# Projection stage: the low part of the first token weight block moves from GpSimd to the Vector engine, and the rotary product is formed in PSUM

A Trainium2 kernel in raw Bass, reviewed for correctness before it was run.

## The reference

~~~python
import jax, jax.numpy as jnp
from jax import lax
import numpy as np
D_MODEL = 1024
BATCH = 1
SEQ = 2048
DEPTH = 1
DEC_BATCH = 8
DEC_SEQ = 8
PAST_LEN = 4096
PAGE_SIZE = 128
HD = 64
N_ATT_HEADS = D_MODEL // 128
ATT_WIDTH = N_ATT_HEADS * HD
MLSTM_HEADS = 4
MLSTM_WIDTH = D_MODEL - ATT_WIDTH
MLSTM_HD = MLSTM_WIDTH // MLSTM_HEADS
ROT_DIM = HD // 4
ROPE_THETA = 500000.0
DILATED = ((128, 1), (512, 4), (2048, 16))
MAX_WINDOW = 2048
BLOCK = 128
CONV_W = 4
CHUNK = 128
D_FF = 4 * D_MODEL
EPS = 1e-6
IN_SIZES = (ATT_WIDTH, ATT_WIDTH, ATT_WIDTH, 2 * MLSTM_WIDTH, MLSTM_WIDTH, MLSTM_WIDTH, 2 * MLSTM_HEADS)
IN_COLS = sum(IN_SIZES)
IN_SPLITS = tuple(int(s) for s in np.cumsum(IN_SIZES)[:-1])
kernel_name = 'dilated_swa_mlstm_hybrid_step'
def rms_norm(x, g):
    xf = x.astype(jnp.float32)
    y = xf * lax.rsqrt(jnp.mean(xf * xf, axis=-1, keepdims=True) + EPS)
    return (y * g.astype(jnp.float32)).astype(x.dtype)
def rotary(x, pos):
    half = ROT_DIM // 2
    inv_freq = ROPE_THETA ** (-jnp.arange(half, dtype=jnp.float32) / half)
    ang = pos.astype(jnp.float32)[:, None] * inv_freq[None, :]
    cos = jnp.cos(ang)[None, :, None, :]
    sin = jnp.sin(ang)[None, :, None, :]
    x1 = x[..., :half].astype(jnp.float32)
    x2 = x[..., half:ROT_DIM].astype(jnp.float32)
    rot = jnp.concatenate([x1 * cos - x2 * sin, x2 * cos + x1 * sin], axis=-1).astype(x.dtype)
    return jnp.concatenate([rot, x[..., ROT_DIM:]], axis=-1)
def from_blocks(x, B, S, dil):
    L = S // dil
    rest = x.shape[3:]
    x = x.reshape((B, dil, -1) + rest)[:, :, :L]
    perm = (0, 2, 1) + tuple(range(3, x.ndim))
    return x.transpose(perm).reshape((B, S) + rest)
def banded_residue_attention(q, k, v, window, dil):
    B, S, H, Dh = q.shape
    L = S // dil
    nb = -(-L // BLOCK)
    Lp = nb * BLOCK
    sub_w = window // dil
    def to_blocks(x):
        x = x.reshape(B, L, dil, H, Dh).transpose(0, 2, 1, 3, 4).reshape(B * dil, L, H, Dh)
        x = jnp.pad(x, ((0, 0), (0, Lp - L), (0, 0), (0, 0)))
        return x.reshape(B * dil, nb, BLOCK, H, Dh)
    def with_prev(x):
        prev = jnp.pad(x[:, :-1], ((0, 0), (1, 0), (0, 0), (0, 0), (0, 0)))
        return jnp.concatenate([prev, x], axis=2)
    qb = to_blocks(q)
    kk = with_prev(to_blocks(k))
    vv = with_prev(to_blocks(v))
    s = jnp.einsum('bnqhd,bnkhd->bnhqk', qb, kk, preferred_element_type=jnp.float32)
    qi = jnp.arange(BLOCK)
    ki = jnp.arange(2 * BLOCK) - BLOCK
    rel = qi[:, None] - ki[None, :]
    start = jnp.arange(nb) * BLOCK
    valid = ((rel >= 0) & (rel <= sub_w))[None] & ((start[:, None, None] + ki[None, None, :]) >= 0)
    s = jnp.where(valid[None, :, None], s, -jnp.inf)
    mx = jnp.max(s, axis=-1, keepdims=True)
    p = jnp.exp(s - mx)
    den = jnp.sum(p, axis=-1)
    o = jnp.einsum('bnhqk,bnkhd->bnqhd', p.astype(v.dtype), vv, preferred_element_type=jnp.float32)
    o = o / jnp.swapaxes(den, 2, 3)[..., None]
    lse = jnp.swapaxes(mx[..., 0] + jnp.log(den), 2, 3)
    return from_blocks(o, B, S, dil), from_blocks(lse, B, S, dil)
def combine_by_denominator(outs, lses):
    w = jax.nn.softmax(jnp.stack(lses, 0), axis=0)
    return jnp.einsum('gbth,gbthd->bthd', w, jnp.stack(outs, 0))
def dilated_attention_prompt(q, k, v):
    outs, lses = [], []
    for window, dil in DILATED:
        o, lse = banded_residue_attention(q, k, v, window, dil)
        outs.append(o)
        lses.append(lse)
    return combine_by_denominator(outs, lses)
def dilated_attention_sample(q, kc, vc):
    B, T, H, Dh = q.shape
    W = kc.shape[1] - T
    ti = jnp.arange(T)
    outs, lses = [], []
    for window, dil in DILATED:
        j = jnp.arange(window // dil + 1)
        idx = W + ti[:, None] - dil * j[None, :]
        valid = idx >= 0
        idx = jnp.maximum(idx, 0)
        kg = kc[:, idx]
        vg = vc[:, idx]
        s = jnp.einsum('bthd,btjhd->bthj', q, kg, preferred_element_type=jnp.float32)
        s = jnp.where(valid[None, :, None, :], s, -jnp.inf)
        mx = jnp.max(s, axis=-1, keepdims=True)
        p = jnp.exp(s - mx)
        den = jnp.sum(p, axis=-1)
        o = jnp.einsum('bthj,btjhd->bthd', p.astype(vc.dtype), vg, preferred_element_type=jnp.float32)
        outs.append(o / den[..., None])
        lses.append(mx[..., 0] + jnp.log(den))
    return combine_by_denominator(outs, lses)
def mlstm_chunkwise(q, k, v, ig, lf, C0, n0, m0, chunk):
    B, T, H, D = q.shape
    nc = T // chunk
    to_c4 = lambda x: x.reshape(B, nc, chunk, H, D).transpose(1, 0, 3, 2, 4)
    to_c3 = lambda x: x.reshape(B, nc, chunk, H).transpose(1, 0, 3, 2)
    causal = jnp.tril(jnp.ones((chunk, chunk), dtype=bool))
    def step(carry, inp):
        C, n, m = carry
        qc, kc, vc, igc, lfc = inp
        b = jnp.cumsum(lfc, axis=-1)
        a = b + m[..., None]
        Dm = b[..., :, None] - b[..., None, :] + igc[..., None, :]
        Dm = jnp.where(causal, Dm, -jnp.inf)
        mt = jnp.maximum(a, jnp.max(Dm, axis=-1))
        w_inter = jnp.exp(a - mt)
        Wm = jnp.exp(Dm - mt[..., None])
        sc = jnp.einsum('bhtd,bhsd->bhts', qc, kc) * Wm
        num = w_inter[..., None] * jnp.einsum('bhtd,bhde->bhte', qc, C) + jnp.einsum('bhts,bhse->bhte', sc, vc)
        den = w_inter * jnp.einsum('bhtd,bhd->bht', qc, n) + jnp.sum(sc, axis=-1)
        h = num / jnp.maximum(jnp.abs(den), jnp.exp(-mt))[..., None]
        mT = mt[..., -1]
        wT_inter = jnp.exp(a[..., -1] - mT)
        wT = jnp.exp(b[..., -1:] - b + igc - mT[..., None])
        C_new = wT_inter[..., None, None] * C + jnp.einsum('bhs,bhsd,bhse->bhde', wT, kc, vc)
        n_new = wT_inter[..., None] * n + jnp.einsum('bhs,bhsd->bhd', wT, kc)
        return (C_new, n_new, mT), h
    (C1, n1, m1), hs = lax.scan(step, (C0, n0, m0), (to_c4(q), to_c4(k), to_c4(v), to_c3(ig), to_c3(lf)))
    h = hs.transpose(1, 0, 3, 2, 4).reshape(B, T, H, D)
    return h, C1, n1, m1
def mixer_block(h, pos, past, w_in, b_gate, w_conv, b_conv, mh_norm_g, w_out):
    B, T, _ = h.shape
    f32 = jnp.float32
    proj = jnp.einsum('btd,dc->btc', h, w_in)
    qa, ka, va, qk_raw, vb, ob, gates = jnp.split(proj, IN_SPLITS, axis=-1)
    qa = rotary(qa.reshape(B, T, N_ATT_HEADS, HD), pos) * (HD ** -0.5)
    ka = rotary(ka.reshape(B, T, N_ATT_HEADS, HD), pos)
    va = va.reshape(B, T, N_ATT_HEADS, HD)
    if past is None:
        att = dilated_attention_prompt(qa, ka, va)
        n_keep = min(MAX_WINDOW, T)
        new_k, new_v = ka[:, T - n_keep:], va[:, T - n_keep:]
        conv_buf = jnp.zeros((B, CONV_W - 1, 2 * MLSTM_WIDTH), h.dtype)
        C0 = jnp.zeros((B, MLSTM_HEADS, MLSTM_HD, MLSTM_HD), f32)
        n0 = jnp.zeros((B, MLSTM_HEADS, MLSTM_HD), f32)
        m0 = jnp.zeros((B, MLSTM_HEADS), f32)
        chunk = CHUNK if T % CHUNK == 0 else T
    else:
        win_k, win_v, conv_buf, C0, n0, m0 = past
        kc = jnp.concatenate([win_k.astype(ka.dtype), ka], axis=1)
        vc = jnp.concatenate([win_v.astype(va.dtype), va], axis=1)
        att = dilated_attention_sample(qa, kc, vc)
        n_keep = win_k.shape[1]
        new_k, new_v = kc[:, -n_keep:], vc[:, -n_keep:]
        C0, n0, m0 = C0.astype(f32), n0.astype(f32), m0.astype(f32)
        chunk = T
    xp = jnp.concatenate([conv_buf.astype(h.dtype), qk_raw], axis=1)
    conv = b_conv + sum(xp[:, w:w + T] * w_conv[w] for w in range(CONV_W))
    new_conv = xp[:, T:]
    qb, kb = jnp.split(jax.nn.silu(conv), 2, axis=-1)
    qb = qb.reshape(B, T, MLSTM_HEADS, MLSTM_HD).astype(f32)
    kb = kb.reshape(B, T, MLSTM_HEADS, MLSTM_HD).astype(f32) * (MLSTM_HD ** -0.5)
    vb = vb.reshape(B, T, MLSTM_HEADS, MLSTM_HD).astype(f32)
    ig, fg = jnp.split((gates + b_gate).astype(f32), 2, axis=-1)
    lf = jax.nn.log_sigmoid(fg)
    hb, C1, n1, m1 = mlstm_chunkwise(qb, kb, vb, ig, lf, C0, n0, m0, chunk)
    hb = hb * lax.rsqrt(jnp.mean(hb * hb, axis=-1, keepdims=True) + EPS)
    hb = hb * mh_norm_g.reshape(MLSTM_HEADS, MLSTM_HD).astype(f32)
    hb = hb * jax.nn.sigmoid(ob.reshape(B, T, MLSTM_HEADS, MLSTM_HD).astype(f32))
    mix = jnp.concatenate([att.reshape(B, T, ATT_WIDTH).astype(h.dtype), hb.reshape(B, T, MLSTM_WIDTH).astype(h.dtype)], axis=-1)
    out = jnp.einsum('btc,cd->btd', mix, w_out)
    dt = h.dtype
    return out, (new_k, new_v, new_conv, C1.astype(dt), n1.astype(dt), m1.astype(dt))
def sqrelu_mlp(h, w_up, w_down):
    u = jnp.einsum('btd,df->btf', h, w_up)
    return jnp.einsum('btf,fd->btd', jnp.square(jax.nn.relu(u)), w_down)
def setup_inputs(seed: int = 0) -> dict:
    key = jax.random.key(seed)
    ks = jax.random.split(key, 20)
    nrm = jax.random.normal
    wb = min(MAX_WINDOW, PAST_LEN)
    f_bias = jnp.linspace(3.0, 6.0, MLSTM_HEADS, dtype=jnp.float32)[None, :] + 0.1 * nrm(ks[9], (DEPTH, MLSTM_HEADS))
    i_bias = 0.1 * nrm(ks[10], (DEPTH, MLSTM_HEADS))
    return {
        'x_prompt': nrm(ks[0], (BATCH, SEQ, D_MODEL), jnp.float32),
        'x_sample': nrm(ks[1], (DEC_BATCH, DEC_SEQ, D_MODEL), jnp.float32),
        'cache_win_k': nrm(ks[2], (DEPTH, DEC_BATCH, wb, N_ATT_HEADS, HD), jnp.float32),
        'cache_win_v': nrm(ks[3], (DEPTH, DEC_BATCH, wb, N_ATT_HEADS, HD), jnp.float32),
        'state_conv': nrm(ks[4], (DEPTH, DEC_BATCH, CONV_W - 1, 2 * MLSTM_WIDTH), jnp.float32),
        'state_C': 0.2 * nrm(ks[5], (DEPTH, DEC_BATCH, MLSTM_HEADS, MLSTM_HD, MLSTM_HD), jnp.float32),
        'state_n': 0.2 * nrm(ks[6], (DEPTH, DEC_BATCH, MLSTM_HEADS, MLSTM_HD), jnp.float32),
        'state_m': jax.random.uniform(ks[7], (DEPTH, DEC_BATCH, MLSTM_HEADS), jnp.float32, 0.0, 4.0),
        'norm1_g': 1.0 + 0.01 * nrm(ks[8], (DEPTH, D_MODEL)),
        'w_in': nrm(ks[11], (DEPTH, D_MODEL, IN_COLS)) * D_MODEL ** -0.5,
        'b_gate': jnp.concatenate([i_bias, f_bias], axis=-1),
        'w_conv': nrm(ks[12], (DEPTH, CONV_W, 2 * MLSTM_WIDTH)) * CONV_W ** -0.5,
        'b_conv': 0.01 * nrm(ks[13], (DEPTH, 2 * MLSTM_WIDTH)),
        'mh_norm_g': 1.0 + 0.01 * nrm(ks[14], (DEPTH, MLSTM_WIDTH)),
        'w_out': nrm(ks[15], (DEPTH, D_MODEL, D_MODEL)) * D_MODEL ** -0.5,
        'norm2_g': 1.0 + 0.01 * nrm(ks[16], (DEPTH, D_MODEL)),
        'w_up': nrm(ks[17], (DEPTH, D_MODEL, D_FF)) * D_MODEL ** -0.5,
        'w_down': nrm(ks[18], (DEPTH, D_FF, D_MODEL)) * D_FF ** -0.5,
        'norm_f_g': 1.0 + 0.01 * nrm(ks[19], (D_MODEL,)),
    }
def reference(x_prompt, x_sample, cache_win_k, cache_win_v, state_conv, state_C, state_n, state_m,
              norm1_g, w_in, b_gate, w_conv, b_conv, mh_norm_g, w_out, norm2_g, w_up, w_down, norm_f_g):
    pos_p = jnp.arange(x_prompt.shape[1])
    pos_s = PAST_LEN + jnp.arange(x_sample.shape[1])
    hp, hs = x_prompt, x_sample
    st_p, st_s = [], []
    for l in range(DEPTH):
        params = (w_in[l], b_gate[l], w_conv[l], b_conv[l], mh_norm_g[l], w_out[l])
        a_p, sp = mixer_block(rms_norm(hp, norm1_g[l]), pos_p, None, *params)
        past = (cache_win_k[l], cache_win_v[l], state_conv[l], state_C[l], state_n[l], state_m[l])
        a_s, ss = mixer_block(rms_norm(hs, norm1_g[l]), pos_s, past, *params)
        hp = hp + a_p
        hs = hs + a_s
        hp = hp + sqrelu_mlp(rms_norm(hp, norm2_g[l]), w_up[l], w_down[l])
        hs = hs + sqrelu_mlp(rms_norm(hs, norm2_g[l]), w_up[l], w_down[l])
        st_p.append(sp)
        st_s.append(ss)
    y_prompt = rms_norm(hp, norm_f_g)
    y_sample = rms_norm(hs, norm_f_g)
    pk, pv, pconv, pC, pn, pm = (jnp.stack([s[i] for s in st_p], 0) for i in range(6))
    sk, sv, sconv, sC, sn, sm = (jnp.stack([s[i] for s in st_s], 0) for i in range(6))
    return (y_prompt, y_sample, pk, pv, pconv, pC, pn, pm, sk, sv, sconv, sC, sn, sm)
_drawn_inputs = setup_inputs
def setup_inputs(seed=0):
    import zlib
    import numpy as np
    out = dict(_drawn_inputs(seed))
    spreads = {}
    factors = {'norm1_g': 2.942,
     'mh_norm_g': 45.689,
     'norm2_g': 32.355,
     'norm_f_g': 32.677,
     'b_conv': 8.0}
    for name, (base, spread) in spreads.items():
        noise = np.random.default_rng([zlib.crc32(name.encode()), seed]).standard_normal(out[name].shape)
        drawn = base * np.exp(spread * noise) if base else spread * noise
        out[name] = __import__('jax').numpy.asarray(drawn.astype(out[name].dtype))
    for name, factor in factors.items():
        out[name] = (out[name] * factor).astype(out[name].dtype)
    return out
~~~

## The kernel before

This version passed the check below.

Parts that the change does not touch are left out, as marked.

~~~python
import numpy as np
import concourse.bass as bass
from concourse import mybir
from contextlib import ExitStack
F32 = mybir.dt.float32
F32R = mybir.dt.float32r
BF16 = mybir.dt.bfloat16
ALU = mybir.AluOpType
ACT = mybir.ActivationFunctionType
AX = mybir.AxisListType
P = 128
D = 1024
KC = D // P
SEQ = 2048
DEC_B, DEC_T = 8, 8
NS = DEC_B * DEC_T
NT = SEQ + NS
TILES = SEQ // P + 1
ROWS = TILES * P
H, HD = 8, 64
AW = H * HD
ROT = HD // 4
MH, MD = 4, 128
MW = MH * MD
DFF = 4 * D
WB = 2048
EPS = 1e-6
NEG = -1.0e30
NCH = SEQ // P
QK, KK, VK, OB, VB = range(5)
CONVW = 4
FRONT = 3 * KC * 512 + 2 * D + 2 * (4 + 8 * P) + 2 * (8 * P + NS)
SHARED_AT = FRONT
REC_AT = SHARED_AT + 2184
REC = 11680
TOP = REC_AT + REC
LN_EXP = "natural_log_exp_and_others"
class Chain:
# ... lines 39 to 45 left out
    def link(self, ins):
        self.mark(ins)
        self.wait()
    def loop(self, trips, per):
        return _ChainLoop(self, trips, per)
class _ChainLoop:
# ... lines 52 to 65 left out
class Norm:
# ... lines 67 to 98 left out
    def pe_turn(self, pe, T, s, first):
        pe.wait_ge(self.xn_ready, T + 1)
        if not first:
            pe.wait_ge(self.lo_ready, T - 1)
        for k in range(KC):
            last = self.nc.tensor.transpose(self.tr[2 * s + k // 4][:, (k % 4) * P:(k % 4 + 1) * P],
                                            self.xn[:, s, k * P:(k + 1) * P], self.ident[:])
        last.then_inc(self.turned, 1)
    def act_hi(self, act, T, s, col):
        act.wait_ge(self.turned, T + 1)
        for half in range(2):
            last = self.nc.scalar.activation(self.hi[:, 4 * half:4 * half + 4, bass.ds(col, P)],
                                             self.tr[2 * s + half][:].rearrange("p (k c) -> p k c", k=4), ACT.Copy)
        last.then_inc(self.hi_ready, 1)
    def dve_lo(self, dve, T, s, col):
        dve.wait_ge(self.hi_ready, T + 1)
        for half in range(2):
            last = self.nc.vector.tensor_tensor(
                self.lo[:, 4 * half:4 * half + 4, bass.ds(col, P)],
                self.tr[2 * s + half][:].rearrange("p (k c) -> p k c", k=4),
                self.hi[:, 4 * half:4 * half + 4, bass.ds(col, P)].bitcast(F32), ALU.subtract)
        last.then_inc(self.lo_ready, 1)
    def sync_group(self, sp, n, between=None):
        for t in range(2):
            self.load(sp, t, t, True)
        if between:
            between()
        with sp.Fori(1, n // 2) as i:
            for j in range(2):
                self.load(sp, 2 * i + j, j, False)
    def act_group(self, act, n, between=None):
        self.act_stats(act, 0, 0, 0, True)
        self.act_stats(act, 1, 1, 0, True)
# ... lines 132 to 136 left out
        full = (n - 3) // 2
        with act.Fori(1, full + 1) as i:
            for j in range(2):
                self.act_stats(act, 2 * i + j + 1, (j + 1) % 2, i + (j + 1) // 2, False)
# ... lines 141 to 145 left out
    def dve_group(self, dve, chain, n):
        self.dve_scale(dve, chain, 0, 0)
        full = (n - 1) // 2
        with chain.loop(full, 8) as i:
            for j in range(2):
                self.dve_scale(dve, chain, 2 * i + j + 1, (j + 1) % 2)
# ... lines 152 to 173 left out
def project(K):
    nc, sem = K.nc, K.sem
    GT0, GN = (0, 8), (8, 9)
    SPLIT = 8 * P
    W = KC * 512
    RAW_AT = 3 * W + 2 * D
    ACC_AT = RAW_AT + 2 * (4 + SPLIT)
    with ExitStack() as ctx:
        def sb(name, shape, dt=F32):
            return ctx.enter_context(nc.sbuf_tensor("p1_" + name, shape, dt))
        hT_hi = sb("hT_hi", [P, KC, 9 * P], F32R)
        hT_lo = sb("hT_lo", [P, KC, 9 * P], F32R)
        def front(name, at, shape, dt=F32):
            return K.place("p1_" + name, at, shape, dt)
        w_raw = front("w_raw", 0, [P, KC, 512])
        w_hi = [sb("w_hi0", [P, KC, 512], F32R), front("w_hi1", W, [P, KC, 512], F32R)]
        w_lo = [sb("w_lo0", [P, KC, 512], F32R), front("w_lo1", 2 * W, [P, KC, 512], F32R)]
        wq_hi = [w[:].rearrange("p k c -> p (k c)")[:, 0:KC * P].rearrange("p (k c) -> p k c", k=KC) for w in w_hi]
        wq_lo = [w[:].rearrange("p k c -> p (k c)")[:, 0:KC * P].rearrange("p (k c) -> p k c", k=KC) for w in w_lo]
        xb = front("xb", 3 * W, [P, 2, D])
        first_raw, first_hi, first_lo = (front("first_" + n, KC * P * k, [P, KC, P], dt)
                                         for k, (n, dt) in enumerate((("raw", F32), ("hi", F32R), ("lo", F32R))))
        staged = K.place("p1_staged", 0, [P, 2 * NCH, AW])
        wq_raw = xb[:, 1]
        xn = sb("xn", [P, 2, D])
        small = sb("small", [P, 2, 8])
        gain = sb("gain", [P, D])
        stage = sb("stage", [P, 3, AW])
        rot_a = sb("rot_a", [P, 2, H, ROT])
        rot_b = sb("rot_b", [P, 2, H, ROT])
        rot = sb("rot", [P, 2, TILES, 2 * ROT])
        wg_raw = sb("wg_raw", [P, KC, 8])
        wg_hi = sb("wg_hi", [P, KC, 8], F32R)
        wg_lo = sb("wg_lo", [P, KC, 8], F32R)
        bg = sb("bg", [8, 1])
        raw = front("raw", RAW_AT, [P, 2, 3 + SPLIT])
        sraw = sb("sraw", [P, 2, DEC_B, 3 + DEC_T])
        acc = front("acc", ACC_AT, [P, 2, SPLIT + NS])
        sig = xn[:].rearrange("p s d -> p (s d)")[:, 0:SPLIT + NS]
        wcv = sb("wcv", [P, 8, CONVW])
        bcv = sb("bcv", [P, 8])
        ksc = sb("ksc", [P, 8])
        ct = sb("ct", [P, 8, 27])
        stT = sb("stT", [P, 8, 24])
        st24, lastrows = acc[0:24, 0, 0:8 * P], sig[0:27, 0:8 * P]
        bank = [ctx.enter_context(nc.psum_tensor(f"p1_bank{i}", [P, 512], F32)) for i in range(8)]
        ident = K.ident
        wq_in, wt_in, hi_half, lo_half = sem("p1_wq_in"), sem("p1_wt_in"), sem("p1_hi_half"), sem("p1_lo_half")
        gain_in = sem("p1_gain_in")
        const_in, hi_ready, lo_ready = sem("p1_const_in"), sem("p1_w_hi"), sem("p1_w_lo")
        wg_hi_ready, wg_lo_ready = sem("p1_wg_hi"), sem("p1_wg_lo")
        qk_mm, qk_out = sem("p1_qk_mm"), sem("p1_qk_evac")
        tok_mm, tok_ready, gate_mm, gate_ready = sem("p1_tok_mm"), sem("p1_tok_ready"), sem("p1_gate_mm"), sem("p1_gate_ready")
        conv_done, sig_done, conv_out = sem("p1_conv_done"), sem("p1_sig_done"), sem("p1_conv_out")
        stage_out = [sem(f"p1_stage_out{s}") for s in range(3)]
# ... lines 229 to 242 left out
        GB = (2, 3, 6)
        GW = ((512, 512), (512, 256, 256 + NS))
        GC = ((0, 512), (0, 512, 768))
        NPC = (2, 3)
        QB = (0, 16)
        block = ctx.enter_context(nc.Block(no_gpsimd_drain=True))
        @block.sync
        def _(sp):
# ... lines 251 to 265 left out
            for g in range(2):
                if g == 0:
                    norm.sync_group(sp, GN[0], constants)
                else:
                    for T in range(GT0[1], GT0[1] + GN[1]):
                        norm.load(sp, T, T % 2, False)
                        if T == GT0[1] + 1:
                            sp.wait_ge(lo_ready, 13)
                            load_first()
                base = 13 * g
                sp.wait_ge(norm.xn_ready, 8 + 8 * g)
                sp.dma_start(wq_raw, K.w_qk[1]).then_inc(wq_in, 16)
                sp.wait_ge(qk_mm, QB[g] + NPC[g])
                sp.dma_start(w_raw[:], K.w_tok[0]).then_inc(wt_in, 16)
                with sp.Fori(2, 8) as c:
                    sp.wait_ge(lo_ready, c + base)
                    sp.dma_start(wq_raw, K.w_qk[c]).then_inc(wq_in, 16)
                if g == 0:
                    with sp.Fori(1, 5) as b:
                        sp.wait_ge(lo_ready, b + (base + 8))
                        sp.dma_start(w_raw[:], K.w_tok[b]).then_inc(wt_in, 16)
                    continue
                for b in range(1, 5):
                    sp.wait_ge(lo_ready, b + (base + 8))
                    sp.dma_start(w_raw[:], K.w_tok[b]).then_inc(wt_in, 16)
                    if b == 2:
                        for s in range(2):
# ... lines 293 to 303 left out
            tables.sync_sample(sp)
            sp.wait_ge(lo_ready, 26)
            for x in range(8):
                load_tile(x)
# ... lines 308 to 313 left out
        def _(pool):
            nc.gpsimd.memset(ct[:], 0.0).then_inc(tail_zero, 1)
            pool.wait_ge(wg_hi_ready, 1)
            nc.gpsimd.tensor_tensor(wg_lo[:], wg_raw[:], wg_hi[:].bitcast(F32), ALU.subtract).then_inc(wg_lo_ready, 1)
            def lo(E, dst, hi, src):
                pool.wait_ge(hi_ready, E + 1)
                nc.gpsimd.tensor_tensor(dst, src, hi.bitcast(F32), ALU.subtract).then_inc(lo_ready, 1)
            def lo_token(g, b, j):
                for e, (before, after) in enumerate(((hi_half, lo_half), (hi_ready, lo_ready))):
                    pool.wait_ge(before, b + (5 * g + 1 if e == 0 else 13 * g + 9))
                    k = slice(4 * e, 4 * e + 4)
                    nc.gpsimd.tensor_tensor(w_lo[j][:, k], w_raw[:, k], w_hi[j][:, k].bitcast(F32), ALU.subtract).then_inc(after, 1)
            qr = wq_raw.rearrange("p (k c) -> p k c", k=KC)
            for g in range(2):
                base = 13 * g
                lo(base, first_lo[:], first_hi[:], first_raw[:])
                lo(base + 1, wq_lo[1], wq_hi[1], qr)
                with pool.Fori(1, 4) as i:
                    for j in range(2):
                        lo(base + 2 * i + j, wq_lo[j], wq_hi[j], qr)
                if g == 0:
                    with pool.Fori(0, 2) as i:
                        for j in range(2):
                            lo_token(g, 2 * i + j, j)
                else:
                    for b in range(4):
                        lo_token(g, b, b % 2)
                        if b == 1:
                            for s in range(2):
                                pool.wait_ge(acc_out[s], 16 * 8)
                            pool.wait_ge(conv_out, 16)
                            tables.pool(pool)
                lo_token(g, 4, 0)
        @block.scalar
        def _(act):
            def round_first(g):
                act.wait_ge(wq_in, 16 * (8 * g + 1))
                nc.scalar.activation(first_hi[:], first_raw[:], ACT.Copy).then_inc(hi_ready, 1)
            def constants():
                round_first(0)
                act.wait_ge(const_in, 16 * 7)
                nc.scalar.activation(wg_hi[:], wg_raw[:], ACT.Copy).then_inc(wg_hi_ready, 1)
                act.wait_ge(pe_state, 1)
                nc.scalar.activation(stT[:], bank[0][:, 0:8 * 24].rearrange("p (k c) -> p k c", k=8),
                                     ACT.Copy).then_inc(act_state, 1)
            def round_chunk(g, c, j, free=None):
                act.wait_ge(wq_in, 16 * (c + (8 * g + 1)))
                if free:
                    act.wait_ge(*free)
                nc.scalar.activation(wq_hi[j], qr, ACT.Copy).then_inc(hi_ready, 1)
            def round_block(g, b, free):
                act.wait_ge(wt_in, 16 * (b + (5 * g + 1)))
                act.wait_ge(*free)
                for e, done in enumerate((hi_half, hi_ready)):
                    k = slice(4 * e, 4 * e + 4)
                    nc.scalar.activation(w_hi[b % 2][:, k], w_raw[:, k], ACT.Copy).then_inc(done, 1)
            qr = wq_raw.rearrange("p (k c) -> p k c", k=KC)
            def evac(g, c, j, slot_used=True):
# ... lines 372 to 394 left out
            def keep(g, b, t, slot):
                T = GT0[g] + t
                act.wait_ge(tok_ready, 40 * g + b * GN[g] + t + 1)
                if b == OB:
                    nc.scalar.activation(stage[:, slot], stage[:, slot], ACT.Sigmoid).then_inc(gated, 1)
                    act.wait_ge(gated, T + 1)
                dst = K.win[b] if b in (KK, VK) and T < SEQ // P else K.proj[b]
                act.dma_start(dst[T * P:(T + 1) * P, :], stage[:, slot]).then_inc(stage_out[slot], 16)
            def store_gates(g):
                for q, at in enumerate(GC[g]):
                    act.wait_ge(gate_ready, 2 * g + q + 1)
                    w = min(GW[g][q], SPLIT - at)
# ... lines 407 to 414 left out
            for g in range(2):
# ... lines 416 to 428 left out
                squash(g, 1, 1)
                with act.Fori(1, 3) as i:
                    for j in range(2):
                        round_chunk(g, 2 * i + j + 1, 1 - j, (qk_mm, QB[g] + n * (2 * i + j)))
# ... lines 433 to 444 left out
                R = 2 if g == 0 else 3
# ... lines 446 to 465 left out
                for t in range(nn):
# ... lines 467 to 473 left out
                                                 ACT.Copy).then_inc(tail_ev, 1)
                        act.wait_ge(tail_ev, 2)
                        act.dma_start(K.new_conv_prompt, lastrows[0:3, :]).then_inc(tail_out, 16)
                        act.dma_start(K.new_conv_sample, lastrows[3:27, :]).then_inc(tail_out, 16)
                    if g == 0:
                        T = nn + t
                        norm.act_stats(act, T + 1, (T + 1) % 2, (T + 1) // 2, False)
                        norm.act_hi(act, T, T % 2, t * P)
                if g == 0:
                    round_chunk(1, 1, 1, (tok_mm, 32))
                    norm.act_hi(act, 2 * nn, 0, nn * P)
            act.wait_ge(tail_out, 32)
            for s in range(3):
                act.wait_ge(stage_out[s], 16 * (15 + (20 if s < 2 else 0)))
            for s in range(2):
                act.wait_ge(acc_out[s], 16 * 8)
        @block.vector
        def _(dve):
            chain = Chain(dve, dve_own)
            v = nc.vector
            dve.wait_ge(gain_in, 16)
            def conv(g, c, j, stored):
                dve.wait_ge(qk_out, QB[g] + NPC[g] * (c + 1))
                if stored is not None:
                    dve.wait_ge(acc_out[j], 16 * stored)
                views = [(raw[:, j, :], acc[:, j, 0:SPLIT], lambda a, w: a[:, w:w + SPLIT])]
                if g:
                    views.append((sraw[:, j], acc[:, j, SPLIT:SPLIT + NS].rearrange("p (b t) -> p b t", b=DEC_B),
                                  lambda a, w: a[:, :, w:w + DEC_T]))
                cw = [wcv[:, bass.ds(c, 1), w:w + 1].rearrange("p a b -> p (a b)") for w in range(CONVW)]
                cb = bcv[:, bass.ds(c, 1)]
                for src, dst, cut in views:
                    ins = v.tensor_scalar(dst, cut(src, 0), cw[0], cb, ALU.mult, ALU.add)
                chain.link(ins)
                for w in (1, 2, 3):
                    for src, dst, cut in views:
                        ins = v.scalar_tensor_tensor(dst, cut(src, w), cw[w], dst, ALU.mult, ALU.add)
                    if w < 3:
                        chain.link(ins)
                ins.then_inc(conv_done, 1)
                v.tensor_copy(ct[:, bass.ds(c, 1), 0:3].rearrange("p a b -> p (a b)"), raw[:, j, SPLIT:SPLIT + 3])
                if g:
                    v.tensor_copy(ct[:, bass.ds(c, 1), 3:27].rearrange("p a (b w) -> p (a b) w", w=3),
                                  sraw[:, j, :, DEC_T:DEC_T + 3])
                w = SPLIT + (NS if g else 0)
                dve.wait_ge(sig_done, 8 * g + c + 1)
                v.scalar_tensor_tensor(acc[:, j, 0:w], sig[:, 0:w], ksc[:, bass.ds(c, 1)], acc[:, j, 0:w],
                                       ALU.mult, ALU.mult).then_inc(conv_out, 1)
            def tile_out(g, b, j, t, kind):
                R = 2 if g == 0 else 3
                n = GN[g]
                slot, s, T = t % R, (n * j + t + g) % 2, GT0[g] + t
                ev = 40 * g + b * n + t
                dve.wait_ge(tok_mm, ev + 1)
                uses = (20 if g and slot < 2 else 0) + b * (n // R) + t // R
                if not (isinstance(uses, int) and uses == 0):
                    dve.wait_ge(stage_out[slot], 16 * uses)
                ps = bank[2 + s][:].rearrange("p (h d) -> p h d", h=H)
                st = stage[:, slot].rearrange("p (h d) -> p h d", h=H)
                half = ROT // 2
                def tab(lo, hi):
                    a = rot[:, bass.ds(kind, 1), T, lo:hi]
                    return a.broadcast_to([P, H, hi - lo])
                v.tensor_tensor(rot_a[:, s], ps[:, :, 0:ROT], tab(0, ROT), ALU.mult)
                v.tensor_tensor(rot_b[:, s, :, 0:half], ps[:, :, half:ROT], tab(ROT, ROT + half), ALU.mult)
                v.tensor_tensor(rot_b[:, s, :, half:ROT], ps[:, :, 0:half], tab(ROT + half, 2 * ROT), ALU.mult)
                chain.link(v.tensor_copy(stage[:, slot], bank[2 + s][:]))
                v.tensor_tensor(st[:, :, 0:ROT], rot_a[:, s], rot_b[:, s], ALU.add).then_inc(tok_ready, 1)
            for g in range(2):
                n = GN[g]
                if g == 0:
                    norm.dve_group(dve, chain, n)
                    dve.wait_ge(const_in, 16 * 7)
                    dve.wait_ge(pe_state, 1)
                if g:
                    for slot in range(2):
                        dve.wait_ge(stage_out[slot], 16 * 20)
                for q, w in enumerate(GW[g]):
                    dve.wait_ge(gate_mm, 2 * g + q + 1)
                    v.tensor_scalar(stage[0:8, q, 0:w], bank[GB[q]][0:8, 0:w], bg[:, 0:1], None, ALU.add).then_inc(gate_ready, 1)
                if g == 0:
                    dve.wait_ge(tail_zero, 1)
                for c in range(2):
                    conv(g, c, c, 4 if g else None)
                with chain.loop(3, 6) as i:
                    for j in range(2):
                        conv(g, 2 * i + 2 + j, j, i + (4 * g + 1))
                dve.wait_ge(gate_out, 64 if g == 0 else 64 + 128)
                if g == 0:
                    with chain.loop(2, 2 * n) as i:
                        for j in range(2):
                            for t in range(n):
                                tile_out(g, 2 * i + j, j, t, i)
                    norm.dve_scale(dve, chain, n, 0)
                else:
                    for b in range(4):
                        for t in range(n):
                            tile_out(g, b, b % 2, t, b // 2)
                            if (b, t) == (1, 4):
                                tables.dve_scan(dve)
                            if (b, t) == (1, 7):
                                tables.dve_ends(dve)
                            if (b, t) == (2, 2):
                                tables.dve_gates(dve)
                for t in range(n):
                    tile_out(g, 4, 0, t, 1)
                    if g and t == 1:
                        dve.wait_ge(tabs_mm, 1)
                        tables.dve_tables(dve, tabs_out)
# ... lines 583 to 588 left out
        def _(pe):
# ... lines 590 to 595 left out
            def first(g, q, part=None):
                at, w = GC[g][q], GW[g][q]
                split_products(nc, bank[q][:, 0:w],
                               [(first_hi[:, k], first_lo[:, k], hT_hi[:, k, at:at + w],
                                 hT_lo[:, k, at:at + w]) for k in range(KC)], qk_mm, part=part)
            def between(t):
                if t == 1:
                    pe.wait_ge(const_in, 16 * 7)
# ... lines 604 to 606 left out
                if t == 4:
                    pe.wait_ge(act_state, 1)
                    pe.wait_ge(lo_ready, 1)
                    pe.wait_ge(norm.lo_ready, 4)
                if t in (4, 5):
                    first(0, 0, range(4 * (t - 4), 4 * (t - 3)))
# ... lines 613 to 616 left out
            def chunk(g, c, j):
                n = NPC[g]
                pe.wait_ge(lo_ready, c + (13 * g + 1))
                for q in range(n):
                    at, w = GC[g][q], GW[g][q]
# ... lines 622 to 625 left out
            def tokens(g, b, j, turn=False):
                n = GN[g]
                for t in range(n):
                    ev = n * b + (40 * g + t)
                    if g == 0 and j == 0 and t == 0 and not isinstance(b, int):
                        pe.wait_ge(tok_ready, ev)
                    else:
                        pe.wait_ge(tok_ready, ev - 1)
                    if g and j == 0 and t == 1:
                        pe.wait_ge(qk_out, QB[1] + 8 * NPC[1])
                    def split(k):
                        if t == 0 and k in (0, 4):
                            pe.wait_ge((lo_half, lo_ready)[k // 4], b + (5 * g + 1, 13 * g + 9)[k // 4])
                    split_products(nc, bank[2 + (n * j + t + g) % 2][:],
                                   [(hT_hi[:, k, t * P:(t + 1) * P], hT_lo[:, k, t * P:(t + 1) * P],
# ... lines 641 to 643 left out
            for g in range(2):
                n = GN[g]
                if g == 0:
                    norm.pe_group(pe, n, between)
                    pe.wait_ge(norm.lo_ready, n)
                    gates(0, 1)
                    first(0, 1)
                else:
                    pe.wait_ge(lo_ready, 14)
                    pe.wait_ge(norm.lo_ready, 12)
                    pe.wait_ge(qk_out, QB[1])
                    first(1, 0)
                    pe.wait_ge(tok_ready, 40)
                    gates(1, 0)
                    norm.pe_turn(pe, 2 * n - 2, 0, False)
                    gates(1, 1)
                    first(1, 1)
                    pe.wait_ge(norm.lo_ready, 2 * n - 1)
                    gates(1, 2)
                    pe.wait_ge(gate_ready, 3)
# ... lines 664 to 683 left out
class GateTables:
    RP, RS = NCH * MH, DEC_B * MH
    R = RP + RS
    SCAN, M_DONE, G_DONE, LAST = 4, 5, 9, 10
    TABLES = ("u", "w_in", "e_mt", "w_T")
    def __init__(self, K, sb, bank):
        self.K, self.bank = K, bank
        R = self.R
# ... lines 692 to 704 left out
    def pool(self, pool):
        g, s = self.K.nc.gpsimd, self.s
        RP, R = self.RP, self.R
# ... lines 708 to 713 left out
    def sync_load(self, sp):
        K, s, t = self.K, self.s, self.t
        RP, R = self.RP, self.R
# ... lines 717 to 720 left out
    def sync_ends(self, sp):
        K, nc, s, t = self.K, self.K.nc, self.s, self.t
        RP = self.RP
# ... lines 724 to 729 left out
    def sync_m(self, sp):
        K, nc, s = self.K, self.K.nc, self.s
        RP = self.RP
# ... lines 733 to 738 left out
    def sync_weights(self, sp):
        K, nc, s, t = self.K, self.K.nc, self.s, self.t
        RP = self.RP
# ... lines 742 to 749 left out
    def sync_sample(self, sp):
        K, nc, s, t = self.K, self.K.nc, self.s, self.t
        RP, R = self.RP, self.R
# ... lines 753 to 818 left out
class Slots:
    BANKS = 4
    FIRST = 3
# ... lines 822 to 878 left out
def mix_prompt(K):
    nc, sem = K.nc, K.sem
    HW = HD + 2
    HV = HD + 1
    VW = MD + 1
    T = Slots()
    with ExitStack() as ctx:
        def sb(name, shape, dt=F32):
            return ctx.enter_context(nc.sbuf_tensor("mx_" + name, shape, dt))
        C = K.C
# ... lines 889 to 916 left out
        sc = [ctx.enter_context(nc.psum_tensor(f"mx_sc{i}", [P, 2, 512], F32)) for i in range(2)]
        rot = [ctx.enter_context(nc.psum_tensor(f"mx_rot{i}", [P, 512], F32)) for i in range(4)]
# ... lines 919 to 931 left out
        DMAS = (1, 4, 1)
        LEAD = (1, 1, 2)
# ... lines 934 to 1084 left out
        def _(act):
            A = nc.scalar.activation
# ... lines 1087 to 1329 left out
class OutHead:
# ... lines 1331 to 1357 left out
    def load_w(self, sp, q):
        sp.dma_start(self.w_raw[:, 2 * q:2 * q + 2], self.K.ins["w_out"][:, 2 * q:2 * q + 2, :]).then_inc(self.w_in[q], 16)
    def load(self, sp, t):
        K, p, rows = self.K, t % 2, slice(t * P, (t + 1) * P)
        sp.dma_start(self.pt[p][:], K.parts[:, rows, :].rearrange("a p (h c) -> p a h c", h=H)).then_inc(self.tile_in[p], 16)
        sp.dma_start(self.mb[p][:], K.mix[rows, AW:D]).then_inc(self.tile_in[p], 16)
    def round(self, act, q):
        act.wait_ge(self.w_in[q], 16)
        self.K.nc.scalar.activation(self.w_hi[:, 2 * q:2 * q + 2], self.w_raw[:, 2 * q:2 * q + 2], ACT.Copy).then_inc(self.w_hi_ready[q], 1)
    def rest(self, eng, engine, q):
        eng.wait_ge(self.w_hi_ready[q], 1)
        engine.tensor_tensor(self.w_lo[:, 2 * q:2 * q + 2], self.w_raw[:, 2 * q:2 * q + 2],
                             self.w_hi[:, 2 * q:2 * q + 2].bitcast(F32), ALU.subtract).then_inc(self.w_lo_ready[q], 1)
    def exp(self, act, t):
        act.wait_ge(self.shifted, t + 1)
        S = self.st[:, t % 2]
        self.K.nc.scalar.activation(S[:, 1], S[:, 1], ACT.Exp).then_inc(self.exps, 1)
    def shift(self, dve, chain, t):
# ... lines 1376 to 1379 left out
        chain.link(v.tensor_tensor(S[:, 0, 1], S[:, 0, 0], neg[:, 2], ALU.min))
        v.tensor_tensor(S[:, 1], S[:, 0, 1:2].broadcast_to([P, 3, H]), neg, ALU.subtract).then_inc(self.shifted, 1)
    def combine(self, dve, chain, t):
        v, p = self.K.nc.vector, t % 2
# ... lines 1384 to 1410 left out
KT = 13
OLD = 12 * P
KEYS = OLD + NS
QW = 32
def sample_tables():
# ... lines 1416 to 1435 left out
    return np.tile(mask[:, 0:OLD], (rows, 1)), np.tile(mask_new.reshape(DEC_T, DEC_B, NS), (rows, 1, 1))
# ... lines 1437 to 1441 left out
class Turns:
    BANKS = 3
# ... lines 1444 to 1465 left out
SAMPLE_ROWS = 5
# ... lines 1467 to 1475 left out
def mix_sample(K):
    nc, sem = K.nc, K.sem
    VW = MD + 1
    BH = DEC_B * MH
    S0 = SEQ
    PAIRS = H // 2
    T = Turns()
    with ExitStack() as ctx:
        def sb(name, shape, dt=F32):
            return ctx.enter_context(nc.sbuf_tensor("sm_" + name, shape, dt))
        O = K.out
# ... lines 1487 to 1524 left out
        bank = [ctx.enter_context(nc.psum_tensor(f"sm_bank{i}", [P, 512], F32)) for i in range(8)]
        SC, PV, ML = (3, 4), 5, (6, 7)
# ... lines 1527 to 1534 left out
        NML = 4
        MEAN_SQUARE = 11
        DC = [[(h, b) for h in half for b in range(DEC_B)] for half in ((0, 1), (2, 3))]
        DC = [[part[i:i + 3] for i in range(0, 16, 3)] for part in DC]
# ... lines 1539 to 1599 left out
        def _(pool):
# ... lines 1601 to 1615 left out
            for q in range(3):
                pool.wait_ge(O.w_in[q], 16)
                g.tensor_copy(O.w_hi[:, 2 * q:2 * q + 2], O.w_raw[:, 2 * q:2 * q + 2]).then_inc(O.w_hi_ready[q], 1)
                O.rest(pool, g, q)
        def rows(x):
            return P if x < 12 else NS
        @block.scalar
        def _(act):
            A = nc.scalar.activation
# ... lines 1625 to 1634 left out
            def exps(b):
                p = b % 2
                act.wait_ge(s["maxed"], b + 1)
                A(pr[:, p], pr[:, p], ACT.Exp, bias=st[:, p, 4:5], accum_out=st[:, p, 5:6]).then_inc(s["exps"], 1)
            def probs(b):
                for i in (0, 2):
# ... lines 1641 to 1679 left out
        def _(dve):
# ... lines 1681 to 1692 left out
            def masked(b, c):
# ... lines 1694 to 1699 left out
                v.tensor_tensor_reduce(pr[:, p, 512 * c:512 * c + w], bank[SC[n % 2]][:, 0:w], table, 1.0, 2 * NEG,
                                       ALU.add, ALU.max, st[:, p, c:c + 1]).then_inc(s["masked"], 1)
            def maxed(b):
                p = b % 2
                dve.wait_ge(s["masked"], 4 * b + 4)
                v.reduce_max(st[:, p, 4:5], st[:, p, 0:4], AX.X, negate=True).then_inc(s["maxed"], 1)
            def first_half(b):
                for ci in range(3):
# ... lines 1708 to 1713 left out
            def probs(b):
                for i in (1, 3):
# ... lines 1716 to 1722 left out
                    ins.then_inc(s["copied_d"], 1)
            def second_half(b, between=None):
                p = b % 2
                probs(b)
                if between:
                    between()
                dve.wait_ge(s["exps"], b + 1)
                v.reciprocal(st[:, p, 6:7], st[:, p, 5:6]).then_inc(s["inverse"], 1)
                dve.wait_ge(s["summed"], b + 1)
                dve.wait_ge(s["inverse"], b + 1)
                v.tensor_scalar(osb[:, b], bank[PV][:, 0:2 * HD], st[:, p, 6:7], None, ALU.mult).then_inc(s["o_ready"], 1)
            def kwms(half):
                for h in (2 * half, 2 * half + 1):
# ... lines 1736 to 1917 left out
def project_out(K):
    nc, sem = K.nc, K.sem
    NP = SEQ // P
    HEAD = 6
    with ExitStack() as ctx:
        O, M = K.out, K.to_mlp
        xt, xn, small, xg = O.xt, O.xn, O.small, O.xg
        bank = [ctx.enter_context(nc.psum_tensor(f"out_bank{i}", [P, 512], F32)) for i in range(8)]
# ... lines 1926 to 1960 left out
        def _(pool):
# ... lines 1962 to 1968 left out
            pool.wait_ge(M.wu_hi_ready, 1)
            g.tensor_tensor(M.wu_lo0[:], M.wu_raw[:], M.wu_hi0[:].bitcast(F32), ALU.subtract).then_inc(M.wu_lo_ready, 1)
        @block.scalar
        def _(act):
            A = nc.scalar.activation
            nc.scalar.preload_act_table_set(LN_EXP)
            def hi(t):
# ... lines 1976 to 1979 left out
                for e in range(2):
                    ins = A(O.mT_hi[:, p, 4 * e:4 * e + 4, 0:w],
                            bank[2 * p + e][:].rearrange("p (k c) -> p k c", k=4)[:, :, 0:w], ACT.Copy)
                ins.then_inc(hi_ready, 1)
            def store(t):
                act.wait_ge(added, 2 * t + 2)
# ... lines 1986 to 2025 left out
        def _(dve):
# ... lines 2027 to 2029 left out
            def lo(t):
                p, w = t % 2, width(t)
                dve.wait_ge(hi_ready, t + 1)
                for e in range(2):
                    ins = v.tensor_tensor(O.mT_lo[:, p, 4 * e:4 * e + 4, 0:w],
                                          bank[2 * p + e][:].rearrange("p (k c) -> p k c", k=4)[:, :, 0:w],
                                          O.mT_hi[:, p, 4 * e:4 * e + 4, 0:w].bitcast(F32), ALU.subtract)
                ins.then_inc(lo_ready, 1)
            def add(t):
                rows, x = width(t), xt[t % 3]
# ... lines 2040 to 2082 left out
        def _(pe):
            def turn(t):
# ... lines 2085 to 2089 left out
                if t >= 2:
                    pe.wait_ge(lo_ready, t - 1)
                if 0 <= t - 3 < HEAD:
                    pe.wait_ge(n_lo, t - 2)
# ... lines 2094 to 2098 left out
            def norm_turn(n):
                p = (n + 1) % 2
                pe.wait_ge(scaled, n + 1)
                pe.wait_ge(lo_ready, n + 2)
                for k in range(KC):
                    ins = nc.tensor.transpose(bank[2 * p + k // 4][:, (k % 4) * P:(k % 4 + 1) * P],
                                              xn[:, k * P:(k + 1) * P], K.ident[:])
                ins.then_inc(n_turned, 1)
            def products(t, e):
                p, w = t % 2, width(t)
                def split(k):
                    if t == 0 and k % 2 == 0:
                        pe.wait_ge(O.w_lo_ready[k // 2], 1)
                if e == 0:
                    pe.wait_ge(lo_ready, t + 1)
                if t >= 2:
                    pe.wait_ge(added, 2 * t + e - 3)
# ... lines 2116 to 2126 left out
def mlp(K):
    nc, sem = K.nc, K.sem
    GT0, GN = (0, 6, 12), (6, 6, 5)
    PIECE = (3 * P, 3 * P, 2 * P + NS // 2)
    FB = DFF // 256
    G = len(GN)
    with ExitStack() as ctx:
        def sb(name, shape, dt=F32):
            return ctx.enter_context(nc.sbuf_tensor("mlp_" + name, shape, dt))
        M = K.to_mlp
# ... lines 2137 to 2152 left out
        bank = [ctx.enter_context(nc.psum_tensor(f"mlp_bank{i}", [P, 512], F32)) for i in range(8)]
# ... lines 2154 to 2161 left out
        DB = tuple(FB * GT0[g] for g in range(G))
# ... lines 2163 to 2167 left out
        TURNS = {(14, 3): 0, (14, 5): 1, (15, 0): 2, (15, 1): 3, (15, 2): 4, (15, 3): 5}
        block = ctx.enter_context(nc.Block(no_gpsimd_drain=True))
        @block.sync
        def _(sp):
            CB = (WB - DEC_T) // 6
# ... lines 2173 to 2227 left out
        def _(pool):
            g_ = nc.gpsimd
            def split_up(E, s):
                pool.wait_ge(wu_hi_ready, E + 1)
                g_.tensor_tensor(wu_lo[s][:], wu_raw[:], wu_hi[s][:].bitcast(F32), ALU.subtract).then_inc(wu_lo_ready, 1)
            def split_down(E, s):
                pool.wait_ge(wd_hi_ready, E + 1)
                g_.tensor_tensor(wd_lo[s][:], wd_raw[:], wd_hi[s][:].bitcast(F32), ALU.subtract).then_inc(wd_lo_ready, 1)
            def split_u(g, E, s):
                w = PIECE[g]
                for k in range(4):
# ... lines 2239 to 2241 left out
                    g_.tensor_tensor(u_lo[s][:, m, cols], u2[:, m, cols], u_hi[s][:, m, cols].bitcast(F32),
                                     ALU.subtract).then_inc(u_lo_ready, 1)
            split_up(1, 1)
            split_down(0, 0)
            for g in range(G):
                split_u(g, FB * g, 0)
                def step(f, j, up=True, down=True, u=True):
                    E = f + FB * g
# ... lines 2250 to 2271 left out
        def _(act):
            A = nc.scalar.activation
# ... lines 2274 to 2302 left out
            def final(g):
# ... lines 2304 to 2313 left out
                for t in range(n):
                    T = GT0[g] + t
# ... lines 2316 to 2359 left out
            for g in range(G):
# ... lines 2361 to 2369 left out
                def step(f, j, up=True, down=True, u=True):
                    E = f + FB * g
# ... lines 2372 to 2557 left out
def mixers(K):
    with ExitStack() as ctx:
        def sb(name, shape):
            return ctx.enter_context(K.nc.sbuf_tensor("shared_" + name, shape, F32))
# ... lines 2562 to 2575 left out
INPUTS = [
# ... lines 2577 to 2585 left out
OUTPUTS = [
# ... lines 2587 to 2594 left out
def hybrid_step(nc, ins, outs, debug=None):
    K = Kernel()
# ... lines 2597 to 2602 left out
    def dram(name, shape):
        kind = "ExternalOutput" if debug and name in debug else "Internal"
        return nc.dram_tensor(name, shape, F32, kind=kind).ap()
# ... lines 2606 to 2617 left out
    with ExitStack() as ctx:
        stage_sems = []
        def sem(name):
            stage_sems.append(nc.alloc_semaphore(name=name))
            return stage_sems[-1]
        K.sem = sem
        K.ident = ctx.enter_context(nc.sbuf_tensor("ident", [P, P], F32))
        K.tab_p = ctx.enter_context(nc.sbuf_tensor("tab_p", [P, 4, NCH * MH], F32))
        K.tab_s = ctx.enter_context(nc.sbuf_tensor("tab_s", [NS, 4, MH], F32))
        K.wti = ctx.enter_context(nc.sbuf_tensor("wti", [P, (NCH + DEC_B) * MH], F32))
        K.ident_ready, K.ident_value = ctx.enter_context(nc.semaphore("ident_ready")), 2
# ... lines 2629 to 2641 left out
        with nc.sbuf_tensor("front", [P, FRONT], F32):
# ... lines 2643 to 2650 left out
def lay_out(i):
# ... lines 2652 to 2662 left out
    pos[SEQ:NT] = np.tile(4096 + np.arange(DEC_T), DEC_B)
# ... lines 2664 to 2693 left out
def kernel(**inputs):
# ... lines 2695 to 2698 left out
    ins = {n: nc.dram_tensor("in_" + n, s, F32, kind="ExternalInput").ap() for n, s in INPUTS}
    outs = {n: nc.dram_tensor("out_" + n, s, F32, kind="ExternalOutput").ap() for n, s in OUTPUTS}
# ... lines 2701 to 2704 left out
~~~

## The change

The residual half of token block 0 in each group is split off on the Vector engine, inside the convolution of chunk 6, so that TensorE need not wait for the slower GpSimd at the turn from chunks to token blocks. GpSimd keeps blocks 1 to 4. The rotary step drops the `rot_a` buffer: the matmul bank is copied to `stage` first, the cosine product is then formed in place in PSUM, and the final add takes one operand from PSUM and one from SBUF.

~~~diff
--- before.py
+++ after.py
@@ -198,9 +198,8 @@
         xn = sb("xn", [P, 2, D])
         small = sb("small", [P, 2, 8])
         gain = sb("gain", [P, D])
         stage = sb("stage", [P, 3, AW])
-        rot_a = sb("rot_a", [P, 2, H, ROT])
         rot_b = sb("rot_b", [P, 2, H, ROT])
         rot = sb("rot", [P, 2, TILES, 2 * ROT])
         wg_raw = sb("wg_raw", [P, KC, 8])
         wg_hi = sb("wg_hi", [P, KC, 8], F32R)
@@ -331,13 +330,14 @@
                 with pool.Fori(1, 4) as i:
                     for j in range(2):
                         lo(base + 2 * i + j, wq_lo[j], wq_hi[j], qr)
                 if g == 0:
-                    with pool.Fori(0, 2) as i:
+                    lo_token(g, 1, 1)
+                    with pool.Fori(1, 2) as i:
                         for j in range(2):
                             lo_token(g, 2 * i + j, j)
                 else:
-                    for b in range(4):
+                    for b in range(1, 4):
                         lo_token(g, b, b % 2)
                         if b == 1:
                             for s in range(2):
                                 pool.wait_ge(acc_out[s], 16 * 8)
@@ -491,9 +491,15 @@
         def _(dve):
             chain = Chain(dve, dve_own)
             v = nc.vector
             dve.wait_ge(gain_in, 16)
-            def conv(g, c, j, stored):
+            def lo_first(g):
+                dve.wait_ge(lo_ready, 13 * g + 8)
+                for e, (rounded, split) in enumerate(((hi_half, lo_half), (hi_ready, lo_ready))):
+                    dve.wait_ge(rounded, (5 * g + 1, 13 * g + 9)[e])
+                    k = slice(4 * e, 4 * e + 4)
+                    v.tensor_tensor(w_lo[0][:, k], w_raw[:, k], w_hi[0][:, k].bitcast(F32), ALU.subtract).then_inc(split, 1)
+            def conv(g, c, j, stored, between=None):
                 dve.wait_ge(qk_out, QB[g] + NPC[g] * (c + 1))
                 if stored is not None:
                     dve.wait_ge(acc_out[j], 16 * stored)
                 views = [(raw[:, j, :], acc[:, j, 0:SPLIT], lambda a, w: a[:, w:w + SPLIT])]
@@ -514,8 +520,10 @@
                 v.tensor_copy(ct[:, bass.ds(c, 1), 0:3].rearrange("p a b -> p (a b)"), raw[:, j, SPLIT:SPLIT + 3])
                 if g:
                     v.tensor_copy(ct[:, bass.ds(c, 1), 3:27].rearrange("p a (b w) -> p (a b) w", w=3),
                                   sraw[:, j, :, DEC_T:DEC_T + 3])
+                if between:
+                    between(g)
                 w = SPLIT + (NS if g else 0)
                 dve.wait_ge(sig_done, 8 * g + c + 1)
                 v.scalar_tensor_tensor(acc[:, j, 0:w], sig[:, 0:w], ksc[:, bass.ds(c, 1)], acc[:, j, 0:w],
                                        ALU.mult, ALU.mult).then_inc(conv_out, 1)
@@ -533,13 +541,13 @@
                 half = ROT // 2
                 def tab(lo, hi):
                     a = rot[:, bass.ds(kind, 1), T, lo:hi]
                     return a.broadcast_to([P, H, hi - lo])
-                v.tensor_tensor(rot_a[:, s], ps[:, :, 0:ROT], tab(0, ROT), ALU.mult)
                 v.tensor_tensor(rot_b[:, s, :, 0:half], ps[:, :, half:ROT], tab(ROT, ROT + half), ALU.mult)
                 v.tensor_tensor(rot_b[:, s, :, half:ROT], ps[:, :, 0:half], tab(ROT + half, 2 * ROT), ALU.mult)
-                chain.link(v.tensor_copy(stage[:, slot], bank[2 + s][:]))
-                v.tensor_tensor(st[:, :, 0:ROT], rot_a[:, s], rot_b[:, s], ALU.add).then_inc(tok_ready, 1)
+                v.tensor_copy(stage[:, slot], bank[2 + s][:])
+                chain.link(v.tensor_tensor(ps[:, :, 0:ROT], ps[:, :, 0:ROT], tab(0, ROT), ALU.mult))
+                v.tensor_tensor(st[:, :, 0:ROT], ps[:, :, 0:ROT], rot_b[:, s], ALU.add).then_inc(tok_ready, 1)
             for g in range(2):
                 n = GN[g]
                 if g == 0:
                     norm.dve_group(dve, chain, n)
@@ -554,11 +562,13 @@
                 if g == 0:
                     dve.wait_ge(tail_zero, 1)
                 for c in range(2):
                     conv(g, c, c, 4 if g else None)
-                with chain.loop(3, 6) as i:
+                with chain.loop(2, 6) as i:
                     for j in range(2):
                         conv(g, 2 * i + 2 + j, j, i + (4 * g + 1))
+                conv(g, 6, 0, 4 * g + 3, lo_first)
+                conv(g, 7, 1, 4 * g + 3)
                 dve.wait_ge(gate_out, 64 if g == 0 else 64 + 128)
                 if g == 0:
                     with chain.loop(2, 2 * n) as i:
                         for j in range(2):
~~~

## The check

The check is the build for the chip, then a run in the instruction-level simulator with its race detector on. The run must end, and the outputs must be finite and agree with the reference within bounds. The ways it can end:

A. it passes
B. a data race: two accesses to the same memory (SBUF, PSUM or DRAM) that nothing orders, a PSUM bank conflict among them
C. a semaphore race: a wait that different increments can meet, or an increment or clear that is not ordered with a wait and can change what the wait sees
D. deadlock or hang: instructions wait on each other for ever, whether the build finds the cycle, the simulator stops, or the run times out
E. NaN or inf turns up in an output or on the way
F. wrong values: finite, but they differ from the reference by more than the check allows
G. a read of memory that was never written or still holds another tile's data, or an access out of bounds
H. the build refuses the kernel: no space, an operand or instruction that the hardware rules do not allow, or a check of the builder such as low-precision accumulation
I. the chip stops the program with an error

## The review, before the run

**Two engines on `lo_ready` and `lo_half`.** This is the first risk.
- In group g, GpSimd raises `lo_ready` eight times (first chunk, chunk 1, chunks 2–7). Vector gives the ninth and GpSimd gives 10 to 13.
- `dve.wait_ge(lo_ready, 13 * g + 8)` puts Vector's increment after GpSimd's eighth.
- GpSimd's tenth needs `hi_ready` at 13g+10. That comes from ACT rounding block 1, which needs `wt_in`. SP loads block 1 only after `sp.wait_ge(lo_ready, b + (base + 8))`, which is 13g+9 for b=1. So the tenth follows Vector's.
- `lo_half` behaves the same way. In group 1, waiting for `lo_ready` 21 already covers GpSimd's fifth `lo_half`. GpSimd's next one needs `hi_half` at 5g+2, behind the same SP load.
- Every increment is totally ordered, and the totals stay 13 and 5 per group. TensorE's waits for 5g+1 and 13g+9 are met by Vector.

**Buffers of `lo_first`.**
- `w_raw` and `w_hi[0]` are ordered by `hi_half` and `hi_ready`.
- `w_lo[0]` overlaps `wq_lo[0]` of chunk 6. ACT's `act.wait_ge(*free)` precedes the rounding and protects this slot, as it did for GpSimd.
- `w_raw` is reloaded only after 13g+9, and Vector finishes its first half before its second.
- Block 2 reuses slot 0 only after TensorE has consumed block 0.

**Loop counts.**
- A conv has three links, so `chain.loop(2, 6)` plus two straight convs gives 18, as before.
- Chunks 2–5 run in the loop, then 6 and 7. `stored` of 4g+3 equals the old `i + (4*g+1)` at i=2.
- GpSimd covers block 1, then `Fori(1, 2)` for blocks 2 and 3, then 4. Group 1 uses `range(1, 4)` and then 4, and `tables.pool` still runs at b == 1.

**Deadlock.** Vector now waits for ACT's rounding of block 0 before it emits `conv_out` for chunk 6.
- This locks up only if ACT places that rounding after something that needs `conv_out` 6 or `conv_done` 7. ACT's order there is not shown.
- `conv_done` for chunk 6 fires before the new wait, so the sigmoid of chunk 6 can proceed.
- Block 0 needs only slot 0, free once chunk 6's matmuls end, so an early rounding is natural.
- `evac` has a `slot_used` argument and `raw` has two slots. This suggests ACT can run ahead of `conv_out`.

**In-place rotary product.**
- The two `rot_b` products and the copy read the bank before the cosine product overwrites columns 0:16 of each head. All four run in order on Vector.
- What remains unfenced is only write-after-read on one in-order engine.
- The true dependences are product to add through PSUM, `rot_b` to add, and copy to add on `stage`. They sit behind `chain.link` on the last of the four instructions. The old code already relied on a link covering earlier instructions.
- Links per tile stay at one, so `chain.loop(2, 2 * n)` is right.

**PSUM.**
- TensorE rewrites a bank only after `tok_ready` at ev-1. The bank alternates, so tile ev-2's add is done, and that add is now the bank's last reader.
- With n=9 the alternation holds: b=1, t=8 gives s=0, then b=2, t=0 gives s=1.
- Each Vector instruction has one PSUM input, as the Trainium skill's PSUM page requires, and its PSUM write is fp32.
- The Vector write leaves the written bits alone. The bank is rewritten for a fresh tile as before.

**Safe.** `rot_a` has no other use in the code shown. Operands and rounding are the same fp32 products and sums, so values do not change. Removing a buffer only frees space.

**Least trusted place.** The wait inside `conv(g, 6, 0, 4 * g + 3, lo_first)`, because ACT's order around it is hidden. Next is the unfenced overwrite of `ps`.

A 78%, B 7%, C 4%, D 7%, E 0.5%, F 1.5%, G 0.5%, H 1%, I 0.5%

Forecast: A

## The result

The version failed with a data race.

~~~text
RaceCondition: Single-core race (core 0)
WRITE(p1_bank2) without proper synchronization with prior op READ(p1_bank2) which is DVE instruction #119, but this WRITE is only synchronized with DVE instructions through #114.
Prior Instruction I-1588 : DVE TensorCopy out=[dt.float32@p1_stage_set:[[1536, 128], [1, 512]]] in=[dt.float32@p1_bank2_set:[[512, 128], [1, 512]]] 
Current Instruction I-1589 : DVE TensorTensor out=[dt.float32@p1_bank2_set:[[512, 128], [64, 8], [1, 16]]] in=[dt.float32@p1_bank2_set:[[512, 128], [64, 8], [1, 16]], dt.float32@p1_rot_set:R[DVE_tmp_1592][[1088, 128], [0, 8], [1, 16]]] op=AluOpType.mult  update:S[p1_dve_own]++1
~~~

## The repair

A later version passed the same check. Against the failing version:

~~~diff
--- before.py
+++ after.py
@@ -536,23 +536,24 @@
                 uses = (20 if g and slot < 2 else 0) + b * (n // R) + t // R
                 if not (isinstance(uses, int) and uses == 0):
                     dve.wait_ge(stage_out[slot], 16 * uses)
                 ps = bank[2 + s][:].rearrange("p (h d) -> p h d", h=H)
                 st = stage[:, slot].rearrange("p (h d) -> p h d", h=H)
                 half = ROT // 2
                 def tab(lo, hi):
                     a = rot[:, bass.ds(kind, 1), T, lo:hi]
                     return a.broadcast_to([P, H, hi - lo])
+                rot_a = bank[7 if g else 1][:, 128 * s:128 * s + 128].rearrange("p (h d) -> p h d", h=H)
+                v.tensor_tensor(rot_a, ps[:, :, 0:ROT], tab(0, ROT), ALU.mult)
                 v.tensor_tensor(rot_b[:, s, :, 0:half], ps[:, :, half:ROT], tab(ROT, ROT + half), ALU.mult)
                 v.tensor_tensor(rot_b[:, s, :, half:ROT], ps[:, :, 0:half], tab(ROT + half, 2 * ROT), ALU.mult)
-                v.tensor_copy(stage[:, slot], bank[2 + s][:])
-                chain.link(v.tensor_tensor(ps[:, :, 0:ROT], ps[:, :, 0:ROT], tab(0, ROT), ALU.mult))
-                v.tensor_tensor(st[:, :, 0:ROT], ps[:, :, 0:ROT], rot_b[:, s], ALU.add).then_inc(tok_ready, 1)
+                chain.link(v.tensor_copy(stage[:, slot], bank[2 + s][:]))
+                v.tensor_tensor(st[:, :, 0:ROT], rot_a, rot_b[:, s], ALU.add).then_inc(tok_ready, 1)
             for g in range(2):
                 n = GN[g]
                 if g == 0:
                     norm.dve_group(dve, chain, n)
                     dve.wait_ge(const_in, 16 * 7)
                     dve.wait_ge(pe_state, 1)
                 if g:
                     for slot in range(2):
                         dve.wait_ge(stage_out[slot], 16 * 20)
~~~

## Why

**The lines at fault.** They are in `tile_out`:

`v.tensor_copy(stage[:, slot], bank[2 + s][:])`
`chain.link(v.tensor_tensor(ps[:, :, 0:ROT], ps[:, :, 0:ROT], tab(0, ROT), ALU.mult))`

The copy reads all 512 columns of a bank. The next Vector instruction writes columns 0:16 of each of the eight 64-column heads in that same bank. No semaphore stands between them.

`chain.link` marks the instruction it is given and waits for it afterwards. Here it is attached to the writer. It orders the writer before the final add, but it does not order the copy before the writer.

**How the message comes about.** The copy I-1588 is Vector instruction #119, and it reads `p1_bank2`. The product I-1589 writes `p1_bank2`, and the only ordering it inherits covers Vector instructions "through #114". Since 119 is greater than 114, nothing that the detector accepts says the read has finished when the write begins. Program order on Vector did not count as that ordering here. The `update:S[p1_dve_own]++1` in the message is the link's own increment. It sits on the write, one instruction too late for this pair.

The two `rot_b` products stand in the same position. They read `ps[:, :, half:ROT]` and `ps[:, :, 0:half]`, both inside the overwritten columns, and no link follows them before the write. The tool names only the copy.

**Why the old code passed.** The product went to `rot_a`, a separate buffer, so Vector only read the bank. The single link, on the copy, fenced everything the final add needs: `rot_a`, `rot_b` and the copied `stage`. Writing the product in place added a write-after-read on the bank, while the number of links stayed at one.

**The repair.** The line `rot_a = bank[7 if g else 1][:, 128 * s:128 * s + 128]...` gives the product its own home again. It needs 8 × 16 = 128 columns per value of `s`, which the slice provides. The product now writes bank 1 or 7 and only reads bank 2+s, so the conflicting write is gone. This is a cure; the conflict is not merely hidden.

The link returns to the copy and again stands between all producers and the add. The add reads one PSUM operand and one SBUF operand, and the SBUF `rot_a` stays removed. One link per tile still fits `chain.loop(2, 2 * n)`.

**Lines with no part in it.** `lo_first`, the shortened conv loop and the new GpSimd trip ranges are unchanged by the repair, and the repaired version passes with them.

**A smaller alternative, not run.** Keep the product in place and also link the copy. That makes two links per tile, so the loop's second argument would become `4 * n`.

**Not settled.** The message does not give the loop trip or say what provided the ordering up to #114. The register-held index of `p1_rot` fits group 0, where `kind` is the loop variable. What else uses banks 1 and 7 is partly in omitted lines, so their being free at that time rests on the passing run.

## On a chip

Nothing shown proves harm on a chip. The Trainium skill's page "VectorE: DVE Perf Modes" measures stale data for an unfenced read after a write on this engine, but it gives no measurement for a write after a read, where the earlier instruction starts first. The failing run shows only that the detector objects.

## The review in hindsight

The review found the exact pair and then dismissed it: "What remains unfenced is only write-after-read on one in-order engine." It assumed that order of issue on Vector is enough for the race detector when the hazard is a write after a read. No line of code was offered to close that.

The kernel pointed the other way. Before the change Vector never wrote the token bank in `tile_out`. Within a group, the reuse of `rot_b[:, s]`, also a write after a read on Vector, is ordered by a semaphore round trip: the add raises `tok_ready`, TensorE waits with `pe.wait_ge(tok_ready, ev - 1)`, and Vector waits on `tok_mm` before it writes that half again. The new overwrite of `ps` has no such path.

Asking which semaphore lies between the copy and the product would have given the answer: none, because the link follows the product.

"Links per tile stay at one" was read as reassurance. The count was right for the loop, but a new dependence with no new link was the warning. The review named this place second among the least trusted, yet gave B only 7% and ranked the hidden ACT order above it.

## What to carry to other kernels

When a change turns an out-of-place result into an in-place one, list every earlier reader of the overwritten bytes and name the wait that orders each before the write, even when all are on one engine. In this run the detector did not accept program order on Vector for a write after a read in PSUM. When a fence moves to a different instruction, check which pairs it now separates, because a fence placed behind the writer does not order earlier readers before that writer.
